# A change to a kernel

A Trainium2 kernel in Tile. Each change is traced through the code before it is run; then its result is given, and at the end why.

## The inputs

From the reference program:

~~~python
D_MODEL = 1024
BATCH = 1
SEQ = 256
DEPTH = 1
N_META = 16
BLOCK = 128
PAD_FRONT = BLOCK - N_META
HEAD_DIM = 64
FOX_HEADS = 8
SWA_Q_HEADS = 8
SWA_KV_HEADS = 2
WINDOW = 128
N_BUCKETS = 32
MAX_DISTANCE = 128
D_FF = 2816
EPS = 1e-6
NEG = -1e30
FORGET_BIAS_INIT = 2.0
FOX_W = FOX_HEADS * HEAD_DIM
SWA_QW = SWA_Q_HEADS * HEAD_DIM
SWA_KVW = SWA_KV_HEADS * HEAD_DIM
D_IN = 3 * FOX_W + FOX_HEADS + SWA_QW + 2 * SWA_KVW + 2 * D_MODEL
DEPTH_2 = 2
N_MIXERS = 2
N_A = (DEPTH_2 + 1) // 2
N_B = DEPTH_2 // 2
CHUNK = 128
A_WIDTH = D_MODEL
A_GROUPS = 8
A_GROUP_DIM = A_WIDTH // A_GROUPS
N_HEADS = 8
HEAD_DIM_2 = D_MODEL // N_HEADS // 2
V_HEAD_DIM = 2 * HEAD_DIM_2
QK_WIDTH = N_HEADS * 2 * HEAD_DIM_2
V_WIDTH = N_HEADS * V_HEAD_DIM
Q_BLOCK = 128
ROT_DIM = HEAD_DIM_2 // 4
ROPE_THETA = 500000.0
D_FF_2 = 4 * D_MODEL
PLE_DIM = 256
MAX_POS_OFFSET = 4096
RMS_EPS = 1e-6
LN_EPS = 1e-5
SUBLN_EPS = 1e-5
_drawn_inputs = setup_inputs
def setup_inputs(seed=0):
    out = dict(first_inputs(seed))
    for name, value in second_inputs(seed + 1).items():
        if name != "x":
            out[name + "_2"] = value
    return out
def setup_inputs(seed=0):
    import zlib
    import numpy as np
    out = dict(_drawn_inputs(seed))
    spreads = {}
    factors = {'forget_bias': 28.88,
     'fox_q_norm': 3.124,
     'fox_k_norm': 3.106,
     'swa_q_norm': 5.824,
     'swa_k_norm': 6.53,
     'swa_sinks': 8.0,
     'g_ple_pre_2': 4.957,
     'a_ln_g_2': 3.549,
     'a_ln_b_2': 7.77,
     'b_lam_q1_2': 8.0,
     'b_lam_k1_2': 4.471,
     'b_lam_q2_2': 8.0,
     'b_subln_g_2': 2.701,
     'ple_b_gate_2': 25.636}
    for name, (base, spread) in spreads.items():
        noise = np.random.default_rng([zlib.crc32(name.encode()), seed]).standard_normal(out[name].shape)
        drawn = base * np.exp(spread * noise) if base else spread * noise
        out[name] = __import__('jax').numpy.asarray(drawn.astype(out[name].dtype))
    for name, factor in factors.items():
        out[name] = (out[name] * factor).astype(out[name].dtype)
    return out
~~~

## The kernel

This version passes the check below. Parts that the changes do not touch are left out, as marked.

~~~python
import math
from collections import deque
from contextlib import ExitStack
import numpy as np
import concourse.bass as bass
import concourse.tile as tile
from concourse import mybir
from concourse._compat import with_exitstack
F32 = mybir.dt.float32
F32R = mybir.dt.float32r
I32 = mybir.dt.int32
ACT = mybir.ActivationFunctionType
ALU = mybir.AluOpType
PSUM = bass.MemoryType.PSUM
D = 1024
KD = 8
T = 272
M0 = 16
S = 256
FF = 22
FF2 = 32
NEG = -1e30
EPS = 1e-6
# ... lines 24 to 26 left out
OHL = OH0 + OH1
# ... lines 28 to 47 left out
CC = {"ident": 0, "ones": 128, "bones": 256, "mask": 258, "tril": 530, "invf": 658, "sgn": 659, "end": 660}
def _constants():
# ... lines 50 to 59 left out
    rot = 16
# ... lines 61 to 65 left out
    oh = np.zeros((33, OHL), np.float32)
# ... lines 67 to 80 left out
def kernel_body(ctx, tc, hT_in, w_in_all, par_in, cst_in, oh_in, tab_in, pT_in, pos_in,
                           ln_in, wsT_in, out, plan, upto=99):
    nc = tc.nc
    PEe, V, A, G = nc.tensor, nc.vector, nc.scalar, nc.gpsimd
    perm = ctx.enter_context(tc.tile_pool(name="perm", bufs=1))
    wst_p = ctx.enter_context(tc.tile_pool(name="wst", bufs=1))
    whl_p = ctx.enter_context(tc.tile_pool(name="whl", bufs=1))
    big = ctx.enter_context(tc.tile_pool(name="big", bufs=1))
    tmp = ctx.enter_context(tc.tile_pool(name="tmp", bufs=2))
    ps_p = ctx.enter_context(tc.tile_pool(name="ps", bufs=1, space=PSUM))
    drm = ctx.enter_context(tc.tile_pool(name="drm", bufs=1, space=bass.MemoryType.DRAM))
    LOOK, NST = 3, 4
# ... lines 93 to 113 stand in the diff
        prep_hi(st["u"] + 1)
        prep_lo(st["u"])
        st["u"] += 1
    def need(u):
        while st["u"] <= u + LOOK:
            ahead()
    side = []
    def start(gen):
        s = [0, gen, False]
        side.append(s)
        return s
# ... lines 125 to 155 left out
    def mm3(ps, wh, wl, xh, xl, first, last):
        PEe.matmul(ps, lhsT=wh, rhs=xh, start=first, stop=False)
        PEe.matmul(ps, lhsT=wh, rhs=xl, start=False, stop=False)
        PEe.matmul(ps, lhsT=wl, rhs=xh, start=False, stop=last)
    def mmps():
        return ps_p.tile([128, 512], F32, name="mm", tag="mm", bufs=4)
    def aux(tag):
        return ps_p.tile([128, 512], F32, name="x" + tag, tag="x" + tag, bufs=2 if tag == "o" else 1)
    def gemm(name, groups, K, rhs, ncol, evac):
        for g in groups:
            ps = [mmps() if i < 4 else aux("o") for i in range(len(g))]
            for k in range(K):
                xh, xl = rhs(k)
# ... lines 169 to 178 stand in the diff
        return tmp.tile(shape, dt, name=name, tag=name, bufs=bufs)
    def ta(shape, name):
        return tmp.tile(shape, F32, name=name, tag="ring", bufs=6)
    cst = perm.tile([128, CC["end"]], F32, name="cst")
    par = perm.tile([128, PC["end"]], F32, name="par")
    hT = perm.tile([128, KD, T], F32, name="hT")
    xt = {}
    def C(name, n, p=128):
        return cst[0:p, CC[name]:CC[name] + n]
# ... lines 188 to 207 stand in the diff
    G.memset(nhalf, -0.5)
    def split_x(src, gcol, hi, lo):
        A.activation(out=hi, in_=src, func=ACT.Copy, scale=gcol)
        V.scalar_tensor_tensor(out=lo, in0=src, scalar=gcol, in1=hi.bitcast(F32), op0=ALU.mult, op1=ALU.subtract)
    def split(src, hi, lo):
        A.activation(out=hi, in_=src, func=ACT.Copy)
        V.tensor_tensor(out=lo, in0=src, in1=hi.bitcast(F32), op=ALU.subtract)
    class Sq:
# ... lines 216 to 222 stand in the diff
            self.s.append(s)
            self.last = s
            self.n += 1
        def accum(self, i):
            if 0 < i < 7:
                V.tensor_tensor(out=self.acc, in0=self.acc, in1=self.s[i], op=ALU.add)
        def add(self, src):
            self.square(src)
            self.accum(self.n - 1)
# ... lines 232 to 259 stand in the diff
            A.activation(out=R[:, 0:ncol], in_=rp[:, 0:ncol], func=ACT.Copy)
            res["R"] = R
    def new_x():
        xt["h"] = big.tile([128, KD, T], F32R, name="xh", tag="xh")
        xt["l"] = big.tile([128, KD, T], F32R, name="xl", tag="xl")
    def xr(c0, ncol):
        h, l = xt["h"], xt["l"]
        return lambda k: (h[:, k, c0:c0 + ncol], l[:, k, c0:c0 + ncol])
    def resid(c0, gnext, sq):
        def f(m, ps):
            h = hT[:, m, c0:]
            V.scalar_tensor_tensor(out=h, in0=ps, scalar=0.5, in1=h, op0=ALU.mult, op1=ALU.add)
            split_x(h, P(gnext, m), xt["h"][:, m, c0:], xt["l"][:, m, c0:])
            sq.add(h)
        return f
    def finish(c0=M0):
        for k in range(KD):
            nc.sync.dma_start(out=out[k * 128:(k + 1) * 128, :], in_=hT[:, k, c0:c0 + S])
# ... lines 278 to 298 stand in the diff
        pend = {}
        def evac(m, ps):
            drain(rg)
# ... lines 302 to 318 stand in the diff
        sq2 = Sq(ncol)
        gemm(tag + "_w_out", [[m] for m in range(KD)], FF,
             lambda k: (ah[k // per][:, k % per], al[k // per][:, k % per]), ncol, resid(c0, gnext, sq2))
        return sq2
# ... lines 323 to 352 stand in the diff
    V.tensor_copy(out=idr, in_=ident[0:16, 0:16])
    sel = perm.tile([16, 1024], F32R, name="sel")
    V.tensor_copy(out=sel.rearrange("p (c j) -> p c j", j=64), in_=ident[0:16, 0:16].unsqueeze(2).to_broadcast([16, 16, 64]))
    gq = perm.tile([128, 2], F32, name="gq")
    V.tensor_scalar(out=gq[:, 0:1], in0=P("fox_q_norm"), scalar1=0.125, scalar2=None, op0=ALU.mult)
    V.tensor_scalar(out=gq[:, 1:2], in0=P("swa_q_norm"), scalar1=0.125, scalar2=None, op0=ALU.mult)
    nsink = perm.tile([128, 8], F32, name="nsink")
    V.tensor_scalar(out=nsink, in0=P("swa_sinks", 0, 8), scalar1=-1.0, scalar2=None, op0=ALU.mult)
# ... lines 361 to 367 stand in the diff
        kn = s0[:, 0:1088].rearrange("p (k t) -> p k t", k=4)
        kbn = s0[:, 1088:1360]
        vbn = s0[:, 1360:1744].rearrange("p (k t) -> p k t", k=3)
        qn = slot(1, [128, 4, T], F32, "qn")
        vn = slot(2, [128, 3, 512], F32, "vn")
        gate = [slot(3, [128, 8, S], F32, "ga"), slot(4, [128, 8, S], F32, "gb")]
        of = slot(5, [128, 2, 4, S], F32R, "of")
        osw = slot(6, [128, 2, 4, S], F32R, "osw")
        sb = [slot(7, [128, 4, 416], F32, "sb"), big.tile([128, 4, 416], F32, name="sbf", tag="f")]
        qbn = big.tile([128, 4, T], F32, name="qbn", tag="ep")
        hnk = big.tile([16, 4, T], F32R, name="hnk", tag="pT")
        nck = hnk[0:8, 2:4]
        def evac_R(ps, out):
            V.tensor_tensor(out=out, in0=ps, in1=res["R"][:, T - ps.shape[1]:], op=ALU.mult)
        class HeadNorm:
            def __init__(self):
                self.dst, self.g, self.sp = [], [], None
            def add(self, ps, dst, gcol):
                drain(rg)
                evac_R(ps, dst)
                s = ta([128, T], "hsq")
                A.activation(out=s, in_=dst, func=ACT.Square)
                self.dst.append(dst)
                self.g.append(gcol)
                return start(self.stat(len(self.dst) - 1, s))
            def stat(self, i, s):
                yield 3 + 2 * (i % 4)
                if self.sp is None:
                    self.sp = aux("s")
                for b, (c0, n) in enumerate(TOK3):
                    o = self.rows * b + 2 * i
                    PEe.matmul(self.sp[0:n, o:o + 2], lhsT=s[:, c0:c0 + n], rhs=C("bones", 2), start=True, stop=True)
            def gen(self):
# ... lines 401 to 413 left out
                for i, (dst, g) in enumerate(zip(self.dst, self.g)):
                    pb = aux("o")
# ... lines 416 to 422 left out
        pend = []
        gemm("wk", [[0, 1, 2, 3]], KD, x, T, lambda m, ps: pend.append(hn.add(ps, kn[:, m], P("fox_k_norm"))))
        gemm("wq", [[m] for m in range(4)], KD, x, T, lambda m, ps: pend.append(hn.add(ps, qn[:, m], gq[:, 0:1])))
        for j in range(2):
            d, o = sb[j], ebr.offset + 4 * j * OHL
            for dst, off, step, n in ((d[:, :, 0:144], 127, 8 * OHL - 1, 144), (d[:, :, 144:160], 0, 8 * OHL, 16),
                                      (d[:, :, 160:416], OH0 + 127, 8 * OHL - 1, 256)):
                nc.sync.dma_start(out=dst, in_=bass.AP(ebr.tensor, o + off, [[step, 128], [OHL, 4], [1, n]]))
        pf = mmps()
        for k in range(KD):
            xh, xl = x(k)
            mm3(pf[0:8, 0:T], wfa[:, 0, 8 * k:8 * k + 8], wfa[:, 1, 8 * k:8 * k + 8], xh, xl, k == 0, k == KD - 1)
# ... lines 435 to 453 stand in the diff
        gemm("wqb", [[m] for m in range(4)], KD, x, T, lambda m, ps: pend.append(hn2.add(ps, qbn[:, m], gq[:, 1:2])))
        gemm("wkb", [[0]], KD, x, T, lambda m, ps: pend.append(hn2.add(ps, kbn, P("swa_k_norm"))))
        def v_gen(raw, dst, c0):
            yield 3
            pv = aux("t")
            for b, (t0, n) in enumerate(TOK3):
                PEe.transpose(pv[0:n, 128 * b:128 * b + 128], raw[:, t0:t0 + n], ident)
            A.activation(out=dst[:, 0:2, c0:c0 + 128], in_=pv[:, 0:256].rearrange("p (b c) -> p b c", b=2), func=ACT.Copy)
            A.activation(out=dst[0:16, 2, c0:c0 + 128], in_=pv[0:16, 256:384], func=ACT.Copy)
        def evac_v(dst):
            def f(m, ps):
                raw = big.tile([128, T], F32, name="raw", tag="sin" if m % 2 else "cos")
                evac_R(ps, raw)
                start(v_gen(raw, dst, 128 * m))
# ... lines 468 to 476 left out
        for h in range(8):
            r = slice(64 * (h % 2), 64 * (h % 2) + 64)
            heads.append((h, r, qn[r, h // 2], kn[r, h // 2], vn[:, :, 64 * h:64 * h + 64], None, of, h // 2, h % 2))
        for t in range(4):
            for j in range(2):
                r = slice(64 * j, 64 * j + 64)
                heads.append((t + 4 * j, r, qbn[r, t], kbn[r, :], vbn[:, :, 64 * j:64 * j + 64],
                              sb[j][:, t], osw, t, j))
        hs = {}
# ... lines 486 to 492 stand in the diff
                fb = ta([128, 416], "fb")
                V.tensor_tensor(out=fb[:, 0:144], in0=pb[:, 0:144], in1=C("mask", 272)[:, 128:272], op=ALU.add)
                V.tensor_tensor(out=fb[:, 144:416], in0=pb[:, 0:272], in1=C("mask", 272), op=ALU.add)
            else:
                fb = bias
            sc = aux("s")
            PEe.matmul(sc[:, 0:144], lhsT=q[:, 16:144], rhs=k[:, 0:144], start=True, stop=True)
            PEe.matmul(sc[:, 144:416], lhsT=q[:, 144:272], rhs=k, start=True, stop=True)
            n = ta([128, 418], "ns")
            p = ta([128, 418], "pr")
            mx = tt([128, 8], "mx")
            w = 0 if bias is None else 1
            if w:
                for c0 in (144, 417):
                    G.tensor_copy(out=n[:, c0:c0 + 1], in_=nsink[:, h:h + 1])
            for b, (o0, s0_, l) in enumerate(((0, 0, 144), (145, 144, 272))):
                V.tensor_tensor_reduce(out=n[:, o0:o0 + l], in0=sc[:, s0_:s0_ + l], in1=fb[:, s0_:s0_ + l], scale=-1.0,
                                       scalar=nsink[:, h:h + 1] if w else 3e38, op0=ALU.add, op1=ALU.min,
# ... lines 511 to 516 stand in the diff
                                op0=ALU.mult)
            hs[i] = p
        def at_c(i):
            j = heads[i][8]
            p = hs[i]
            if j == 0:
                hs["o"] = aux("o")
            po = hs["o"]
            pt = aux("t")
            PEe.transpose(pt[:, 0:128], p[:, 0:128], ident)
# ... lines 527 to 535 left out
        def at_e(i):
            h, r, q, k, v, bias, o, t, j = heads[i]
            pt, pc, po = hs.pop(i)
            o0, o1 = po[r, 0:128], po[r, 128:256]
            PEe.matmul(o0, lhsT=v[:, 0], rhs=pt[:, 0:128], start=True, stop=False)
            PEe.matmul(o0, lhsT=v[0:16, 1], rhs=pc[:, 0:128], start=False, stop=True)
            PEe.matmul(o1, lhsT=v[:, 0], rhs=pt[:, 128:256], start=True, stop=False)
            PEe.matmul(o1, lhsT=v[:, 1], rhs=pt[:, 256:384], start=False, stop=False)
            PEe.matmul(o1, lhsT=v[0:16, 2], rhs=pc[:, 128:256], start=False, stop=True)
            if j:
                split(po[:, 0:256], o[:, 0, t], o[:, 1, t])
# ... lines 547 to 560 stand in the diff
                t = tt([128, T], "t")[:, 0:S]
                evac_R(ps, t)
                A.activation(out=gate[g][:, m], in_=t, func=ACT.Tanh, scale=0.5)
            return f
        gemm("wga", [[m] for m in range(KD)], KD, xs, S, evac_gate(0))
        gemm("wgb", [[m] for m in range(KD)], KD, xs, S, evac_gate(1))
        yh = slot(0, [128, KD, S], F32R, "yh")
        yl = slot(1, [128, KD, S], F32R, "yl")
        yf = slot(2, [128, KD, S], F32, "yf")
# ... lines 570 to 581 left out
        sq2 = Sq(S)
        gemm("w_out", [[0, 1, 2, 3], [4], [5], [6], [7]], KD, lambda k: (yh[:, k], yl[:, k]), S, resid(M0, gnext, sq2))
        return sq2
    sq = mixer(sq, "ffn2_norm")
# ... lines 586 to 588 left out
    def late_loads():
        w = big.tile([128, 2, KD, 128], F32, name="wsb", tag="slot3")
        g = slot(7, [128, 2, D], F32, "lnb")
        G.dma_start(out=w[:, 0], in_=wsT_in.rearrange("p (g t) -> p g t", g=KD))
        G.dma_start(out=w[:, 1], in_=bass.AP(ln_in.tensor, ln_in.offset + 2 * D, [[0, 128], [128, KD], [1, 128]]))
        G.dma_start(out=g, in_=bass.AP(ln_in.tensor, ln_in.offset, [[0, 128], [D, 2], [1, D]]))
        V.tensor_tensor(out=w[:, 0], in0=w[:, 0], in1=C("tril", 128).unsqueeze(1).to_broadcast([128, KD, 128]), op=ALU.mult)
        pi = big.tile([128, S], I32, name="posi", tag="sin")
        G.dma_start(out=pi, in_=bass.AP(pos_in.tensor, pos_in.offset, [[0, 128], [1, S]]))
        late["pos"] = pi
        late["ws"], late["bs"], late["ln"] = w[:, 0], w[:, 1], g
    sq = swiglu("ffn2", S, sq, ("g_mix_pre", 0), late_loads)
    if upto == 3:
        return finish()
    FIRST4 = [[0, 1, 2, 3]] + [[m] for m in range(4, KD)]
# ... lines 604 to 637 stand in the diff
                    sq2.accum(i)
                    if m in (3, 5, 7):
                        ahead()
            return sq2
    def proj_tokens(name, m0, evac, rg):
        h, l = xt["h"], xt["l"]
        ps = {(f, b): mmps() for f in range(2) for b in range(2)}
        for k in range(KD):
# ... lines 646 to 653 left out
        drain(rg)
# ... lines 655 to 657 left out
    pl = {}
    def ple_load(i):
        raw = big.tile([128, 2, S], F32, name="praw", tag="praw")
        G.dma_start(out=raw, in_=pT_in[:, i * 2 * S:(i + 1) * 2 * S].rearrange("p (k t) -> p k t", k=2))
        pl["p"] = big.tile([128, 2, 2, S], F32R, name="pT", tag="pT")
        split(raw, pl["p"][:, 0], pl["p"][:, 1])
        pl["e"] = big.tile([128, KD, S], F32, name="ep", tag="ep")
    def ple_proj(i, ms):
        def evac(m, ps):
# ... lines 667 to 706 stand in the diff
        yl = slot(4, [128, KD, S], F32R, "gyl")
        ws, bs, ln = late["ws"], late["bs"], late["ln"]
        def evac_v(b, f, ps):
            A.activation(out=v[:, b, 512 * f:512 * f + 512], in_=ps, func=ACT.Gelu_apprx_tanh, scale=res["r"][:, b:b + 1])
        proj_tokens("a_w_in", 8, evac_v, rg)
        def layernorm():
            yield 2
            for b in range(2):
                st6 = tt([128, 2, 6], "bst")
# ... lines 716 to 721 left out
                yield 3
                V.tensor_scalar(out=v[:, b], in0=v[:, b], scalar1=mv[:, 0:1], scalar2=mv[:, 2:3], op0=ALU.subtract, op1=ALU.mult)
                yield 3
                V.tensor_tensor(out=v[:, b], in0=v[:, b], in1=ln[:, 0], op=ALU.mult)
                yield 3
                V.tensor_tensor(out=v[:, b], in0=v[:, b], in1=ln[:, 1], op=ALU.add)
                yield 3
        lg = start(layernorm())
        def spatial(g):
# ... lines 731 to 737 stand in the diff
            split(t, yh[:, g], yl[:, g])
        def evac_u(m, ps):
            t = tt([128, T], "t")[:, 0:S]
            V.tensor_tensor(out=t, in0=ps, in1=res["R"][:, 0:S], op=ALU.mult)
            A.activation(out=u[:, m], in_=t, func=ACT.Gelu_apprx_tanh)
            if m >= 5:
                drain(lg)
                spatial(m - 5)
# ... lines 746 to 755 stand in the diff
    def rotary_tables():
        pi = late["pos"]
        a, n, t = ta([128, S], "ra"), ta([128, S], "rn"), ta([128, S], "rt")
        yield 6
        V.tensor_copy(out=a, in_=pi)
        cos = big.tile([128, S], F32, name="cos", tag="cos")
        sin = big.tile([128, S], F32, name="sin", tag="sin")
        V.tensor_scalar(out=a, in0=a, scalar1=C("invf", 1), scalar2=None, op0=ALU.mult)
        V.tensor_scalar(out=n, in0=a, scalar1=1.0 / (2 * math.pi), scalar2=12582912.0, op0=ALU.mult, op1=ALU.add)
        V.tensor_scalar(out=n, in0=n, scalar1=12582912.0, scalar2=None, op0=ALU.subtract)
# ... lines 766 to 771 left out
        V.tensor_scalar(out=a, in0=a, scalar1=3.1415925, scalar2=-3.1415925, op0=ALU.min, op1=ALU.max)
        yield 6
        A.activation(out=sin, in_=a, func=ACT.Sin)
        A.activation(out=t, in_=a, func=ACT.Sin, scale=0.5)
        yield 6
        V.tensor_tensor(out=t, in0=t, in1=t, op=ALU.mult)
        V.tensor_scalar(out=cos, in0=t, scalar1=-2.0, scalar2=1.0, op0=ALU.mult, op1=ALU.add)
        V.tensor_scalar(out=sin, in0=sin, scalar1=C("sgn", 1), scalar2=None, op0=ALU.mult)
        rot["c"], rot["s"] = cos, sin
    sq = sqrelu(0, sq, lambda: start(rotary_tables()))
    if upto == 5:
        return finish()
    sq = ple(0, sq, ("g_mix_pre", 1))
# ... lines 785 to 791 stand in the diff
        def evac_v(b, f, ps):
            A.activation(out=v[:, b, 512 * f:512 * f + 512], in_=ps, func=ACT.Copy, scale=res["r"][:, b:b + 1])
        proj_tokens("qkv", 16, evac_v, rg)
        R = res["R"][:, 0:S]
        rc, rs = rot["c"], rot["s"]
        V.tensor_tensor(out=rc, in0=rc, in1=R, op=ALU.mult)
        V.tensor_tensor(out=rs, in0=rs, in1=R, op=ALU.mult)
        swap = list(range(8, 16)) + list(range(8)) + list(range(16, 32))
        def dt(i, shape, name):
            return big.tile(shape, F32, name=name, tag=f"slot{i}")
# ... lines 802 to 813 left out
        def head(h):
# ... lines 815 to 817 left out
            mx = tt([128, 16], "dmx")
            sc = [aux("s"), aux("t")]
            pr = []
            for c in range(2):
                r = slice(64 * c, 64 * c + 64)
                PEe.matmul(sc[c][:, 0:128], lhsT=q[r, 0:128], rhs=k[r, 0:128], start=True, stop=True)
                PEe.matmul(sc[c][:, 128:384], lhsT=q[r, 128:256], rhs=k[r, :], start=True, stop=True)
            for c in range(2):
                n = w[:, 512:896]
                p = w[:, 896 + 384 * c:1280 + 384 * c]
                for b, (c0, l, mk) in enumerate(((0, 128, C("mask", 272)[:, 144:272]), (128, 256, C("mask", 272)[:, 16:272]))):
                    i = 2 * b + c
                    V.tensor_tensor_reduce(out=n[:, c0:c0 + l], in0=sc[c][:, c0:c0 + l], in1=mk, scale=-0.125, scalar=3e38,
                                           op0=ALU.add, op1=ALU.min, accum_out=mx[:, i:i + 1])
# ... lines 832 to 844 stand in the diff
            at = pr[1]
            A.activation(out=at, in_=pt[:, 0:384], func=ACT.Copy)
            yield 3
            po = aux("o")
            vh = lambda b: v[:, b, 128 * h:128 * h + 128]
# ... lines 850 to 856 stand in the diff
            V.tensor_scalar(out=mx[:, 12:14], in0=mx[:, 12:14], scalar1=1.0 / 128, scalar2=1e-5, op0=ALU.mult, op1=ALU.add)
            G.tensor_tensor(out=mx[:, 12:14], in0=mx[:, 12:14], in1=nhalf[:, 0:2], op=ALU.pow)
            for b in range(2):
                A.activation(out=o[:, 128 * b:128 * b + 128], in_=po[:, 128 * b:128 * b + 128], func=ACT.Copy,
                             scale=mx[:, 12 + b:13 + b])
            yield 6
            for b in range(2):
                PEe.transpose(po[:, 256 + 128 * b:384 + 128 * b], o[:, 128 * b:128 * b + 128], ident)
            split_x(po[:, 256:512], rot["g"], oh_[:, h], ol_[:, h])
# ... lines 866 to 876 stand in the diff
    sq = sqrelu(1, sq, lambda: None)
    if upto == 8:
        return finish()
    ple(1, sq, None)
def _pack(inputs, plan, n_units):
    w = {}
    f = lambda n: np.asarray(inputs[n])
    w["ffn1_w_in"], w["ffn1_w_out"] = f("ffn1_w_in")[0], f("ffn1_w_out")[0]
# ... lines 885 to 922 left out
    hT = h.T.reshape(8, 128, T).transpose(1, 0, 2).reshape(128, 8 * T)
# ... lines 924 to 926 left out
    cst, oh = _constants()
# ... lines 928 to 949 left out
~~~

## The check

Each version is built for the chip and then run in the instruction-level simulator with its race detector on. The run must end, and the outputs must be finite and agree with the reference within bounds. A version can fail by a data race, a semaphore race, a deadlock, NaN or inf, wrong values, a read of memory that it has not written, or a refusal by the build. The simulator fills memory that was never written with NaN and refuses most reads of bytes that still belong to an earlier tile. Tile gives a tile its slot at its first write; tiles of one tag take their slots in the order in which the code first writes them, while other ready work may be reordered; a deadlock over slots is found when the kernel is built.

## Change 1, to the kernel above

~~~diff
--- before.py
+++ after.py
@@ -93,21 +93,27 @@
     n_units = (w_in_all.shape[0] // 128)
     st = {"u": 0, "b": 0}
     stage, whi, wlo = {}, {}, {}
-    def load(u):
+    def parts(n):
+        return [slice(i * 1024 // n, (i + 1) * 1024 // n) for i in range(n)]
+    def load(u, n=1):
         if u >= n_units:
             return
         t = wst_p.tile([128, 1024], F32, name="ws", tag="ws", bufs=NST)
-        nc.sync.dma_start(out=t, in_=w_in_all[u * 128:(u + 1) * 128, :])
+        for c in parts(n):
+            nc.sync.dma_start(out=t[:, c], in_=w_in_all[u * 128:(u + 1) * 128, c])
         stage[u] = t
-    def prep_hi(u):
+    def prep_hi(u, n=1):
         if u < n_units:
             h = whl_p.tile([128, 1024], F32R, name="wh", tag="wh", bufs=LOOK + 3)
-            A.activation(out=h, in_=stage[u], func=ACT.Copy)
+            for c in parts(n):
+                A.activation(out=h[:, c], in_=stage[u][:, c], func=ACT.Copy)
             whi[u] = h
-    def prep_lo(u):
+    def prep_lo(u, n=1):
         if u < n_units:
             l = whl_p.tile([128, 1024], F32R, name="wl", tag="wl", bufs=LOOK + 2)
-            V.tensor_tensor(out=l, in0=stage.pop(u), in1=whi[u].bitcast(F32), op=ALU.subtract)
+            s = stage.pop(u)
+            for c in parts(n):
+                V.tensor_tensor(out=l[:, c], in0=s[:, c], in1=whi[u][:, c].bitcast(F32), op=ALU.subtract)
             wlo[u] = l
             load(u + NST)
     def ahead():
@@ -169,10 +175,11 @@
                 for i, m in enumerate(g):
                     wh, wl = block(name, k, m)
                     mm3(ps[i][:, 0:ncol], wh, wl, xh, xl, k == 0, k == K - 1)
-            rest = [evac(m, ps[i][:, 0:ncol]) for i, m in enumerate(g)]
-            for f in rest:
-                if callable(f):
-                    f()
+            stages = [evac(m, ps[i][:, 0:ncol]) or [] for i, m in enumerate(g)]
+            for j in range(max(len(x) for x in stages)):
+                for x in stages:
+                    if j < len(x):
+                        x[j]()
     def slot(i, shape, dt, name):
         return big.tile(shape, dt, name=name, tag=f"slot{i}")
     def tt(shape, name, dt=F32, bufs=2):
@@ -188,20 +195,16 @@
     def P(name, j=0, n=1, p=128):
         return par[0:p, PC[name] + j:PC[name] + j + n]
     hv = hT_in.rearrange("p (k t) -> p k t", k=KD)
+    nc.sync.dma_start(out=hT[:, 0:2], in_=hv[:, 0:2])
     nc.scalar.dma_start(out=par, in_=par_in)
-    nc.sync.dma_start(out=hT[:, 0:2], in_=hv[:, 0:2])
-    load(0)
-    nc.scalar.dma_start(out=hT[:, 2:4], in_=hv[:, 2:4])
+    load(0, 2)
+    nc.sync.dma_start(out=hT[:, 2:4], in_=hv[:, 2:4])
     load(1)
-    nc.scalar.dma_start(out=hT[:, 4:8], in_=hv[:, 4:8])
-    for u in range(2, NST):
+    nc.sync.dma_start(out=hT[:, 4:8], in_=hv[:, 4:8])
+    load(2)
+    nc.sync.dma_start(out=cst, in_=cst_in)
+    for u in range(3, NST):
         load(u)
-    nc.gpsimd.dma_start(out=cst, in_=cst_in)
-    oh = big.tile([33, OHL], F32, name="oh", tag="f")
-    tab = tmp.tile([33, 8], F32, name="tab", tag="tab", bufs=1)
-    nc.gpsimd.memset(tab[32:33, :], NEG)
-    nc.gpsimd.dma_start(out=oh, in_=oh_in)
-    nc.gpsimd.dma_start(out=tab[0:32, :], in_=tab_in)
     ident = C("ident", 128)
     ones = C("ones", 128)
     nhalf = perm.tile([128, 32], F32, name="nhalf")
@@ -216,7 +219,7 @@
         def __init__(self, ncol):
             self.n, self.ncol, self.s = 0, ncol, []
         def square(self, src):
-            s = tt([128, self.ncol], "acc" if self.n == 0 else "sq", bufs=2)
+            s = tt([128, self.ncol], "acc" if self.n == 0 else "sq", bufs=2 if self.n == 0 else 4)
             A.activation(out=s, in_=src, func=ACT.Square)
             if self.n == 0:
                 self.acc = s
@@ -232,28 +235,34 @@
     res = {}
     def norm_gen(sq, ncol, eps, waits, copy=True):
         toks = TOK3 if ncol == T else TOK2
-        nb = len(toks)
         if waits[0]:
             yield waits[0]
-        sp = aux("t")
-        for b, (c0, n) in enumerate(toks):
-            PEe.matmul(sp[0:n, b:b + 1], lhsT=sq.acc[:, c0:c0 + n], rhs=ones[:, 0:1], start=True, stop=False)
-            PEe.matmul(sp[0:n, b:b + 1], lhsT=sq.last[:, c0:c0 + n], rhs=ones[:, 0:1], start=False, stop=True)
-        r = tt([128, 4], "r")
-        V.tensor_scalar(out=r[:, 0:2], in0=sp[:, 0:2], scalar1=1.0 / D, scalar2=eps, op0=ALU.mult, op1=ALU.add)
-        G.tensor_tensor(out=r[:, 0:2], in0=r[:, 0:2], in1=nhalf[:, 0:2], op=ALU.pow)
-        if nb == 3:
-            V.tensor_scalar(out=r[0:16, 2:3], in0=sp[0:16, 2:3], scalar1=1.0 / D, scalar2=eps, op0=ALU.mult, op1=ALU.add)
-            G.tensor_tensor(out=r[0:16, 2:3], in0=r[0:16, 2:3], in1=nhalf[0:16, 0:1], op=ALU.pow)
-        dg = ta([128, 3, 128], "dg")
-        for b, (c0, n) in enumerate(toks):
-            V.tensor_scalar(out=dg[0:n, b, 0:n], in0=ident[0:n, 0:n], scalar1=r[0:n, b:b + 1], scalar2=None, op0=ALU.mult)
-        res["r"] = r
+        sa, sb = aux("t"), aux("s")
+        st = [sa[:, 0:1], sb[:, 0:1], sb[:, 1:2]]
+        def stat(b, src, first, last):
+            c0, n = toks[b]
+            PEe.matmul(st[b][0:n], lhsT=src[:, c0:c0 + n], rhs=ones[:, 0:1], start=first, stop=last)
+        stat(0, sq.acc, True, False)
+        stat(1, sq.acc, True, False)
         if waits[1]:
             yield waits[1]
+        r = tt([128, 4], "r")
+        stat(0, sq.last, False, True)
+        stat(1, sq.last, False, True)
+        if ncol == T:
+            stat(2, sq.acc, True, False)
+            stat(2, sq.last, False, True)
+        for b, (c0, n) in enumerate(toks):
+            V.tensor_scalar(out=r[0:n, b:b + 1], in0=st[b][0:n], scalar1=1.0 / D, scalar2=eps, op0=ALU.mult, op1=ALU.add)
+        G.tensor_tensor(out=r[:, 0:2], in0=r[:, 0:2], in1=nhalf[:, 0:2], op=ALU.pow)
+        if ncol == T:
+            G.tensor_tensor(out=r[0:16, 2:3], in0=r[0:16, 2:3], in1=nhalf[0:16, 0:1], op=ALU.pow)
+        res["r"] = r
+        if waits[2]:
+            yield waits[2]
         rp = aux("t")
         for b, (c0, n) in enumerate(toks):
-            PEe.matmul(rp[:, c0:c0 + n], lhsT=ones[0:n, :], rhs=dg[0:n, b, 0:n], start=True, stop=True)
+            PEe.matmul(rp[:, c0:c0 + n], lhsT=r[0:n, b:b + 1].to_broadcast([n, 128]), rhs=ident[0:n, 0:n], start=True, stop=True)
         res["Rp"] = rp
         if copy:
             R = tt([128, T], "R")
@@ -278,21 +287,26 @@
     sch = ctx.enter_context(tc.manual_schedule())
     new_x()
     sq = Sq(T)
-    for k in range(KD):
+    def first_x(k):
         split_x(hT[:, k], P("ffn1_norm", k), xt["h"][:, k], xt["l"][:, k])
+    first_x(0)
+    prep_hi(0, 2)
+    prep_lo(0, 2)
+    first_x(1)
+    st["u"] = 1
+    for k in range(2, KD):
+        first_x(k)
+        sq.add(hT[:, k - 2])
         if k % 2:
-            if k == 1:
-                prep_hi(0)
-            if k // 2 + 1 <= LOOK:
-                prep_hi(k // 2 + 1)
+            prep_hi(k // 2)
             if k // 2 < LOOK:
                 prep_lo(k // 2)
                 st["u"] += 1
-    for k in range(KD):
+    for k in range(KD - 2, KD):
         sq.add(hT[:, k])
     def swiglu(tag, ncol, sq, gnext, after):
         c0 = T - ncol
-        rg = start(norm_gen(sq, ncol, EPS, (12, 8)))
+        rg = start(norm_gen(sq, ncol, EPS, (42, 1, 4)))
         per = 7 if ncol == T else 8
         ah = [slot(i, [128, per, ncol], F32R, "ah") for i in range((FF + per - 1) // per)]
         al = [slot(4 + i, [128, per, ncol], F32R, "al") for i in range((FF + per - 1) // per)]
@@ -302,17 +316,14 @@
             R = res["R"][:, 0:ncol]
             t = ta([128, T], "t")[:, 0:ncol]
             V.tensor_tensor(out=t, in0=ps, in1=R, op=ALU.mult)
-            def rest():
-                if m < FF:
-                    s = tt([128, T], "s")[:, 0:ncol]
-                    A.activation(out=s, in_=t, func=ACT.Silu)
-                    pend[m] = s
-                else:
-                    j = m - FF
-                    V.tensor_tensor(out=t, in0=t, in1=pend.pop(j), op=ALU.mult)
-                    split(t, ah[j // per][:, j % per], al[j // per][:, j % per])
-            return rest
-        gemm(tag + "_w_in", [[0, FF, 1, FF + 1]] + [[m] for j in range(2, FF) for m in (j, FF + j)],
+            if m < FF:
+                pend[m] = t
+                return [lambda: A.activation(out=t, in_=t, func=ACT.Silu)]
+            j = m - FF
+            def product():
+                V.tensor_tensor(out=t, in0=t, in1=pend.pop(j), op=ALU.mult)
+            return [lambda: None, product, lambda: split(t, ah[j // per][:, j % per], al[j // per][:, j % per])]
+        gemm(tag + "_w_in", [[0, FF, 1, FF + 1, 2, FF + 2]] + [[m] for j in range(3, FF) for m in (j, FF + j)],
              KD, xr(c0, ncol), ncol, evac)
         after()
         new_x()
@@ -323,30 +334,35 @@
     ebd = drm.tile([8, OHL], F32, name="ebd")
     ebr = drm.tile([128, 8 * OHL], F32, name="ebr")
     def bias_vectors():
+        oh = big.tile([33, OHL], F32, name="oh", tag="f")
+        tab = tmp.tile([33, 8], F32, name="tab", tag="tab", bufs=1)
+        G.memset(tab[32:33, :], NEG)
+        G.dma_start(out=oh, in_=oh_in)
+        G.dma_start(out=tab[0:32, :], in_=tab_in)
+        lq = tt([64, 2], "lq", bufs=1)
+        V.tensor_tensor(out=lq, in0=P("lam_q", 0, 2, 64), in1=P("lam_k", 0, 2, 64), op=ALU.mult)
+        yield 24
         e = big.tile([8, OHL], F32, name="eb", tag="ep")
         for c0, n in ((0, OH0), (OH0, OH1)):
             ps = aux("t")
             PEe.matmul(ps[0:8, 0:n], lhsT=tab, rhs=oh[:, c0:c0 + n], start=True, stop=True)
             A.activation(out=e[:, c0:c0 + n], in_=ps[0:8, 0:n], func=ACT.Copy)
+            yield 3
         G.dma_start(out=ebd, in_=e)
         G.dma_start(out=ebr, in_=bass.AP(ebd.tensor, ebd.offset, [[0, 128], [1, 8 * OHL]]))
-    rot = {}
-    def lam_gain():
-        lq = tt([64, 2], "lq", bufs=1)
-        V.tensor_tensor(out=lq, in0=P("lam_q", 0, 2, 64), in1=P("lam_k", 0, 2, 64), op=ALU.mult)
         ps = aux("t")
         PEe.matmul(ps[:, 0:2], lhsT=ones[0:64, :], rhs=lq, start=True, stop=True)
+        yield 3
         le = tt([128, 2], "le", bufs=1)
         A.activation(out=le, in_=ps[:, 0:2], func=ACT.Exp)
+        yield 8
         lam = perm.tile([128, 2], F32, name="lam")
         V.tensor_tensor(out=lam[:, 0:1], in0=le[:, 0:1], in1=le[:, 1:2], op=ALU.subtract)
         V.tensor_scalar(out=lam[:, 0:1], in0=lam[:, 0:1], scalar1=LAMBDA_INIT, scalar2=None, op0=ALU.add)
         V.tensor_scalar(out=lam[:, 1:2], in0=P("subln_g"), scalar1=1.0 - LAMBDA_INIT, scalar2=None, op0=ALU.mult)
         rot["lam"], rot["g"] = lam[:, 0:1], lam[:, 1:2]
-    def early():
-        bias_vectors()
-        lam_gain()
-    sq = swiglu("ffn1", T, sq, "mix_norm", early)
+    rot = {}
+    sq = swiglu("ffn1", T, sq, "mix_norm", lambda: start(bias_vectors()))
     if upto == 1:
         return finish()
     idr = perm.tile([16, 16], F32R, name="idr")
@@ -361,7 +377,7 @@
     wfa = perm.tile([128, 2, 64], F32R, name="wfa")
     split(P("w_fa", 0, 64), wfa[:, 0], wfa[:, 1])
     def mixer(sq, gnext):
-        rg = start(norm_gen(sq, T, EPS, (14, 6)))
+        rg = start(norm_gen(sq, T, EPS, (24, 2, 5)))
         x = xr(0, T)
         xs = xr(M0, S)
         s0 = big.tile([128, 1744], F32, name="s0", tag="slot0")
@@ -435,19 +451,25 @@
         for g in pend:
             drain(g)
         hg = start(hn.gen())
-        z = ta([8, T], "fz")
-        V.tensor_tensor(out=z, in0=pf[0:8, 0:T], in1=res["R"][0:8, :], op=ALU.mult)
-        V.tensor_scalar(out=z, in0=z, scalar1=P("forget_bias", 0, 1, 8), scalar2=None, op0=ALU.add)
-        e = ta([8, T], "fe")
-        V.scalar_tensor_tensor(out=e, in0=z, scalar=-1.0, in1=z, op0=ALU.mult, op1=ALU.min)
-        A.activation(out=e, in_=e, func=ACT.Exp)
-        V.tensor_scalar(out=e, in0=e, scalar1=1.0, scalar2=None, op0=ALU.add)
-        A.activation(out=e, in_=e, func=ACT.Ln)
-        V.scalar_tensor_tensor(out=e, in0=z, scalar=0.0, in1=e, op0=ALU.min, op1=ALU.subtract)
-        c = ta([8, T], "fc")
-        V.tensor_tensor_scan(out=c, data0=ones[0:8, 0:1].to_broadcast([8, T]), data1=e, initial=0.0, op0=ALU.mult, op1=ALU.add)
-        V.tensor_scalar(out=c, in0=c, scalar1=-1.0, scalar2=None, op0=ALU.mult)
-        split(c, nck[:, 0], nck[:, 1])
+        def forget():
+            z = ta([8, T], "fz")
+            V.tensor_tensor(out=z, in0=pf[0:8, 0:T], in1=res["R"][0:8, :], op=ALU.mult)
+            V.tensor_scalar(out=z, in0=z, scalar1=P("forget_bias", 0, 1, 8), scalar2=None, op0=ALU.add)
+            e = ta([8, T], "fe")
+            V.scalar_tensor_tensor(out=e, in0=z, scalar=-1.0, in1=z, op0=ALU.mult, op1=ALU.min)
+            yield 2
+            A.activation(out=e, in_=e, func=ACT.Exp)
+            yield 2
+            V.tensor_scalar(out=e, in0=e, scalar1=1.0, scalar2=None, op0=ALU.add)
+            A.activation(out=e, in_=e, func=ACT.Ln)
+            yield 2
+            V.scalar_tensor_tensor(out=e, in0=z, scalar=0.0, in1=e, op0=ALU.min, op1=ALU.subtract)
+            c = ta([8, T], "fc")
+            V.tensor_tensor_scan(out=c, data0=ones[0:8, 0:1].to_broadcast([8, T]), data1=e, initial=0.0, op0=ALU.mult, op1=ALU.add)
+            yield 2
+            V.tensor_scalar(out=c, in0=c, scalar1=-1.0, scalar2=None, op0=ALU.mult)
+            split(c, nck[:, 0], nck[:, 1])
+        start(forget())
         hn2 = HeadNorm()
         hn2.rows = 10
         pend = []
@@ -486,7 +508,7 @@
         def at_a(i):
             h, r, q, k, v, bias, o, t, j = heads[i]
             if bias is None:
-                pb = aux("t")
+                pb = mmps()
                 e8 = idr[0:8, h:h + 1].to_broadcast([8, 128])
                 PEe.matmul(pb[:, 0:T], lhsT=e8, rhs=nck[:, 0], start=True, stop=False)
                 PEe.matmul(pb[:, 0:T], lhsT=e8, rhs=nck[:, 1], start=False, stop=True)
@@ -511,6 +533,9 @@
                                        accum_out=mx[:, b:b + 1])
                 A.activation(out=p[:, o0:o0 + l + w], in_=n[:, o0:o0 + l + w], func=ACT.Exp, scale=-1.0,
                              bias=mx[:, b:b + 1], accum_out=mx[:, 2 + b:3 + b])
+            hs[i] = (p, mx)
+        def at_b(i):
+            p, mx = hs[i]
             V.reciprocal(out=mx[:, 4:6], in_=mx[:, 2:4])
             for b, (o0, l) in enumerate(((0, 144), (145, 272))):
                 V.tensor_scalar(out=p[:, o0:o0 + l], in0=p[:, o0:o0 + l], scalar1=mx[:, 4 + b:5 + b], scalar2=None,
@@ -547,14 +572,17 @@
         def attn_gen():
             at_a(0)
             yield 4
+            at_b(0)
             for i in range(16):
                 if i < 15:
                     at_a(i + 1)
                     yield 2
                 at_c(i)
                 yield 3
+                if i < 15:
+                    at_b(i + 1)
                 at_e(i)
-                yield 2
+                yield 3
         ag = start(attn_gen())
         def evac_gate(g):
             def f(m, ps):
@@ -604,34 +632,38 @@
     FIRST6 = [[0, 1, 2, 3, 4, 5]] + [[m] for m in range(6, KD)]
     hs_ = hT[:, :, M0:]
     class Post:
-        def __init__(self):
+        def __init__(self, gpost):
+            self.g = gpost
             self.f = big.tile([128, KD, S], F32, name="f", tag="f")
             self.sq = Sq(S)
         def evac(self, m, ps):
             self.sq.add(ps)
-            A.activation(out=self.f[:, m], in_=ps, func=ACT.Copy)
-        def finish(self, gpost, gnext, filler=None):
-            rg = start(norm_gen(self.sq, S, EPS, (3, 4) if filler else (0, 0), False))
+            A.activation(out=self.f[:, m], in_=ps, func=ACT.Copy, scale=P(self.g, m))
+        def finish(self, gnext, filler=None):
+            rg = start(norm_gen(self.sq, S, EPS, (1, 2, 3) if filler else (0, 0, 0), False))
             if filler:
                 filler()
             drain(rg)
             R = res["Rp"][:, 0:S]
-            sq2 = None
-            if gnext:
-                new_x()
-                sq2 = Sq(S)
+            if not gnext:
+                for m in range(0, KD, 2):
+                    t = slot(m // 2, [128, 2, S], F32, "t2")
+                    h = hs_[:, m:m + 2]
+                    V.tensor_tensor(out=t, in0=self.f[:, m:m + 2], in1=R.unsqueeze(1).to_broadcast([128, 2, S]), op=ALU.mult)
+                    V.tensor_tensor(out=h, in0=h, in1=t, op=ALU.add)
+                    nc.sync.dma_start(out=out[m * 128:(m + 2) * 128, :].rearrange("(a p) t -> p a t", p=128), in_=h)
+                return None
+            new_x()
+            sq2 = Sq(S)
             for m in range(KD + 1):
                 if m < KD:
                     t = tt([128, T], "t")[:, 0:S]
                     h = hs_[:, m]
-                    V.scalar_tensor_tensor(out=t, in0=self.f[:, m], scalar=P(gpost, m), in1=R, op0=ALU.mult, op1=ALU.mult)
+                    V.tensor_tensor(out=t, in0=self.f[:, m], in1=R, op=ALU.mult)
                     V.tensor_tensor(out=h, in0=h, in1=t, op=ALU.add)
-                    if gnext:
-                        A.activation(out=xt["h"][:, m, M0:], in_=h, func=ACT.Copy, scale=P(gnext, m))
-                        sq2.square(h)
-                    else:
-                        nc.sync.dma_start(out=out[m * 128:(m + 1) * 128, :], in_=h)
-                if gnext and m:
+                    A.activation(out=xt["h"][:, m, M0:], in_=h, func=ACT.Copy, scale=P(gnext, m))
+                    sq2.square(h)
+                if m:
                     i = m - 1
                     V.scalar_tensor_tensor(out=xt["l"][:, i, M0:], in0=hs_[:, i], scalar=P(gnext, i),
                                            in1=xt["h"][:, i, M0:].bitcast(F32), op0=ALU.mult, op1=ALU.subtract)
@@ -667,40 +699,38 @@
             A.activation(out=pl["e"][:, m], in_=ps, func=ACT.Copy)
         gemm(("proj", i), [[m] for m in ms], 2, lambda k: (pl["p"][:, 0, k], pl["p"][:, 1, k]), S, evac)
     def ple(i, sq, gnext):
-        rg = start(norm_gen(sq, S, EPS, (43, 5)))
-        po = Post()
+        rg = start(norm_gen(sq, S, EPS, (29, 1, 4)))
+        po = Post(("g_ple_post", i))
         def evac(m, ps):
             drain(rg)
             t = ta([128, T], "t")[:, 0:S]
             V.tensor_tensor(out=t, in0=ps, in1=res["R"][:, 0:S], op=ALU.mult)
-            def rest():
-                s = tt([128, T], "s")[:, 0:S]
-                A.activation(out=s, in_=t, func=ACT.Sigmoid, bias=P(("ple_b_gate", i), m))
-                V.tensor_tensor(out=po.f[:, m], in0=s, in1=pl["e"][:, m], op=ALU.mult)
-                po.sq.add(po.f[:, m])
-            return rest
-        gemm(("pgate", i), FIRST6, KD, xr(M0, S), S, evac)
-        return po.finish(("g_ple_post", i), gnext)
+            def product():
+                V.tensor_tensor(out=t, in0=t, in1=pl["e"][:, m], op=ALU.mult)
+                po.sq.square(t)
+            def keep():
+                A.activation(out=po.f[:, m], in_=t, func=ACT.Copy, scale=P(("g_ple_post", i), m))
+                po.sq.accum(m)
+            return [lambda: A.activation(out=t, in_=t, func=ACT.Sigmoid, bias=P(("ple_b_gate", i), m)), product, keep]
+        gemm(("pgate", i), FIRST4, KD, xr(M0, S), S, evac)
+        return po.finish(gnext)
     def sqrelu(i, sq, after):
-        rg = start(norm_gen(sq, S, EPS, (43, 5)))
+        rg = start(norm_gen(sq, S, EPS, (43, 1, 4)))
         ah = [slot(j, [128, 8, S], F32R, "rh") for j in range(4)]
         al = [slot(4 + j, [128, 8, S], F32R, "rl") for j in range(4)]
         def evac(m, ps):
             drain(rg)
             t = ta([128, T], "t")[:, 0:S]
             V.scalar_tensor_tensor(out=t, in0=ps, scalar=0.0, in1=res["R"][:, 0:S], op0=ALU.max, op1=ALU.mult)
-            def rest():
-                s = tt([128, T], "s")[:, 0:S]
-                A.activation(out=s, in_=t, func=ACT.Square)
-                split(s, ah[m // 8][:, m % 8], al[m // 8][:, m % 8])
-            return rest
+            return [lambda: A.activation(out=t, in_=t, func=ACT.Square),
+                    lambda: split(t, ah[m // 8][:, m % 8], al[m // 8][:, m % 8])]
         gemm(("up", i), [[0, 1, 2, 3, 4, 5]] + [[m] for m in range(6, FF2)], KD, xr(M0, S), S, evac)
         after()
-        po = Post()
+        po = Post(("g_ffn_post", i))
         gemm(("down", i), [[m] for m in range(KD)], FF2, lambda k: (ah[k // 8][:, k % 8], al[k // 8][:, k % 8]), S, po.evac)
-        return po.finish(("g_ffn_post", i), ("g_ple_pre", i), lambda: ple_proj(i, range(4, 8)))
+        return po.finish(("g_ple_pre", i), lambda: ple_proj(i, range(4, 8)))
     def gmlp(sq):
-        rg = start(norm_gen(sq, S, EPS, (15, 2)))
+        rg = start(norm_gen(sq, S, EPS, (15, 1, 1)))
         v = slot(1, [128, 2, D], F32, "gv")
         u = slot(0, [128, KD, S], F32, "gu")
         yh = slot(2, [128, KD, S], F32R, "gyh")
@@ -731,7 +761,7 @@
             ps = aux("o")
             for b in range(2):
                 PEe.matmul(ps[:, 128 * b:128 * b + 128], lhsT=v[:, b, 128 * g:128 * g + 128], rhs=ws[:, g], start=True, stop=True)
-            t = tt([128, T], "s")[:, 0:S]
+            t = ta([128, T], "s")[:, 0:S]
             V.tensor_tensor(out=t.rearrange("p (b c) -> p b c", b=2), in0=ps[:, 0:S].rearrange("p (b c) -> p b c", b=2),
                             in1=bs[:, g].unsqueeze(1).to_broadcast([128, 2, 128]), op=ALU.add)
             V.tensor_tensor(out=t, in0=t, in1=u[:, g], op=ALU.mult)
@@ -746,10 +776,10 @@
         gemm("a_w_in", [[m] for m in range(KD)], KD, xr(M0, S), S, evac_u)
         for g in range(3, KD):
             spatial(g)
-        po = Post()
+        po = Post(("g_mix_post", 0))
         gemm("a_w_out", FIRST4, KD, lambda k: (yh[:, k], yl[:, k]), S, po.evac)
         ple_load(0)
-        return po.finish(("g_mix_post", 0), ("g_ffn_pre", 0), lambda: ple_proj(0, range(4)))
+        return po.finish(("g_ffn_pre", 0), lambda: ple_proj(0, range(4)))
     sq = gmlp(sq)
     if upto == 4:
         return finish()
@@ -785,7 +815,7 @@
     if upto == 6:
         return finish()
     def diff(sq):
-        rg = start(norm_gen(sq, S, EPS, (15, 2)))
+        rg = start(norm_gen(sq, S, EPS, (15, 1, 1)))
         v = slot(0, [128, 2, D], F32, "dv")
         oh_ = slot(1, [128, KD, S], F32R, "doh")
         ol_ = slot(2, [128, KD, S], F32R, "dol")
@@ -832,13 +862,16 @@
                     A.activation(out=p[:, c0:c0 + l], in_=n[:, c0:c0 + l], func=ACT.Exp, scale=-1.0, bias=mx[:, i:i + 1],
                                  accum_out=mx[:, 4 + i:5 + i])
                 pr.append(p)
+            yield 6
             V.reciprocal(out=mx[:, 8:12], in_=mx[:, 4:8])
+            V.tensor_scalar(out=mx[:, 8:12].rearrange("p (b c) -> p b c", c=2)[:, :, 1], in0=mx[:, 8:12].rearrange("p (b c) -> p b c", c=2)[:, :, 1],
+                            scalar1=rot["lam"], scalar2=None, op0=ALU.mult)
             for b, (c0, l) in enumerate(((0, 128), (128, 256))):
-                V.tensor_scalar(out=pr[1][:, c0:c0 + l], in0=pr[1][:, c0:c0 + l], scalar1=mx[:, 9 + 2 * b:10 + 2 * b],
-                                scalar2=rot["lam"], op0=ALU.mult, op1=ALU.mult)
+                A.activation(out=pr[1][:, c0:c0 + l], in_=pr[1][:, c0:c0 + l], func=ACT.Copy, scale=mx[:, 9 + 2 * b:10 + 2 * b])
+            for b, (c0, l) in enumerate(((0, 128), (128, 256))):
                 V.scalar_tensor_tensor(out=pr[0][:, c0:c0 + l], in0=pr[0][:, c0:c0 + l], scalar=mx[:, 8 + 2 * b:9 + 2 * b],
                                        in1=pr[1][:, c0:c0 + l], op0=ALU.mult, op1=ALU.subtract)
-            yield 10
+            yield 5
             pt = aux("o")
             for j in range(3):
                 PEe.transpose(pt[:, 128 * j:128 * j + 128], pr[0][:, 128 * j:128 * j + 128], ident)
@@ -850,7 +883,7 @@
             PEe.matmul(po[:, 0:128], lhsT=at[:, 0:128], rhs=vh(0), start=True, stop=True)
             PEe.matmul(po[:, 128:256], lhsT=at[:, 128:256], rhs=vh(0), start=True, stop=False)
             PEe.matmul(po[:, 128:256], lhsT=at[:, 256:384], rhs=vh(1), start=False, stop=True)
-            o = tt([128, T], "s")[:, 0:S]
+            o = ta([128, T], "s")[:, 0:S]
             for b in range(2):
                 A.activation(out=o[:, 128 * b:128 * b + 128], in_=po[:, 128 * b:128 * b + 128], func=ACT.Square,
                              accum_out=mx[:, 12 + b:13 + b])
@@ -866,11 +899,11 @@
         for h in range(KD):
             gemm("qkv", [[h], [8 + h]], KD, xr(M0, S), S, evac_qk)
             start(head(h))
-        po = Post()
+        po = Post(("g_mix_post", 1))
         ple_load(1)
         gemm("w_o", FIRST4, KD, lambda k: (oh_[:, k], ol_[:, k]), S, po.evac)
         drain()
-        return po.finish(("g_mix_post", 1), ("g_ffn_pre", 1), lambda: ple_proj(1, range(4)))
+        return po.finish(("g_ffn_pre", 1), lambda: ple_proj(1, range(4)))
     sq = diff(sq)
     if upto == 7:
         return finish()
~~~

### Trace

1. Hunks in order.
- `parts`, `load(u, n)`, `prep_hi`, `prep_lo`: halves of tiles on tags ws, wh, wl.
- `gemm`: `evac` returns a list of stages, run round by round.
- Start-up DMAs: hT pieces and cst move to the sync queue; oh and tab loads move out.
- `Sq`: tag sq goes from 2 to 4 buffers.
- `norm_gen`: statistics in banks t and s, three waits, no `dg`, broadcast `r` as stationary operand.
- First-x loop: new order of prep, split and squares.
- `swiglu`: first group of six blocks; in-place Silu on ring tiles.
- `bias_vectors`: a generator that takes in `lam_gain`.
- Mixer: `forget` generator, `pb` on tag mm, `at_b` split off, longer yields.
- `Post`: post gain folded into f; last output in pairs through slot0..3.
- `ple`, `sqrelu`, `spatial`, `diff`: staged ring tiles and new waits.

2. Start-up counters. `first_x(0); prep_hi(0, 2); prep_lo(0, 2)` writes columns 0:512 and 512:1024 of wh and wl; `prep_lo(0)` ends in `load(4)`, which reuses ws slot 0 after its last reader. `st["u"] = 1`. At k=3: hi(1), lo(1), u=2. At k=5: hi(2), lo(2), u=3. At k=7: hi(3), and `3 < LOOK` is false. The end state is hi 0..3, lo 0..2, u=3. The next `ahead()` does hi(4), lo(3), and `stage[4]` exists. Squares: k=2..7 adds 0..5, then 6 and 7. All eight are in order, with `last` = s[7].

3. Is any constant read before it is loaded? `ones` and `ident` are read first in `norm_gen`, written by `nc.sync.dma_start(out=cst, in_=cst_in)`. It is a tile write, so Tile supplies the wait. `par` is still loaded before `P("ffn1_norm", k)`.

4. `norm_gen` in PSUM. Two groups stay open across a yield: `stat(0, sq.acc, True, False)` in sa (bank t) and `stat(1, ...)` in sb (bank s). The Trainium skill warns that a second start in one bank and quadrant clears the bits of an open group. The third group, `st[2] = sb[:, 1:2]`, shares sb, but it starts only after `stat(1, sq.last, False, True)` has closed group 1. It clears bits and not data, so column 0 keeps its sum. V then reads 128, 128 and 16 rows; `r[:, 0:2]` is whole before `pow`.

5. The broadcast: `lhsT=r[0:n, b:b+1].to_broadcast([n, 128])`, `rhs=ident[0:n, 0:n]` gives out[p, j] = r[j] on 128 partitions, the value `dg` gave. Shapes [n,128] and [n,n] with n=128 or 16 agree. A zero-step stationary operand already runs as `e8`. `res["r"]` is set before the users in `proj_tokens`.

6. Can another generator take t or s while sa and sb are open? With one slot each, an interposed tile would wait for a read coded later. In ffn1, `bias_vectors` starts only in `after()`, behind `drain(rg)` in `evac`. Its t tiles come in w_out, with 22×8 = 176 block steps against about 24+3+3+3+8 waits, so it ends before the mixer's norm. `HeadNorm.stat` takes s after `drain(rg)` in `add`. In `Post.finish` the filler `ple_proj` uses mm only, and `Rp` in t is consumed before the next norm. No interposition is found.

7. `gemm` stages. `resid`, `Post.evac`, `evac_gate` and the append lambdas return None, hence `or []`. For swiglu's [0,22,1,23,2,24], round 0 is Silu for 0,1,2; round 1 is `product`, after the `pend` entries exist; round 2 is the split. Six `ta` tiles fill the six ring slots; the seventh is written in the next gemm, after all three products are coded. Singles give Silu in block j and the product in block 22+j. PSUM: four mm plus two o for the six outputs, t and s for the norm: eight banks.

8. Space: "sq" grows by 2×1088 bytes, while the printed users of tag "s" (2×1088) all moved to the ring. The ring's maximum stays 418×4 bytes. There is no net growth.

9. `bias_vectors`: oh (tag f) and eb (tag ep) are written before the mixer's sbf and qbn of those tags. `rot = {}` runs before the generator's first step. The memset of partition 32 and the DMAs are as before.

10. `forget`: is nck late, or the ring blocked? It takes about 8 ticks; wqb alone gives 32, far before `attn_gen`. z reads pf in its first step, before mm rotates back. z, e and c hold three slots and hsq of wqb block 0 comes about tick 8. Ring use inside `hn.gen` is left out, which stays a small doubt.

11. Attention. `at_a(0)`, `at_b(0)`, then for i: `at_a(i+1)`, `at_c(i)`, `at_b(i+1)`, `at_e(i)`. So `hs[i]` is the plain p at `at_c(i)`: for i=0 from the first `at_b`, for i=8 from trip 7, for i=15 from trip 14. mx has two buffers, and `at_b(i+1)` precedes `at_a(i+2)`. Ring: fb, ns, pr per fox head; pr2's write is coded after `at_c(0)` has read pr0, so pr0's slot can come free for it. `pb = mmps()` is read at once by two V adds, and a gemm holds one mm. The generator now needs about 130 ticks against 128 in the gates; the drain of `ag` would be in lines left out.

12. `Post` and `ple`. f = gain·y and the norm is taken over y, so f·R equals the old product. In `ple`, FIRST4 gives squares m=0..3 into acc and three sq buffers, then accum 1..3 in `keep`; four buffers suffice. The final path: `t = slot(m // 2, [128, 2, S], ...)`, over slots whose sqrelu tiles are finished; R is the single PSUM operand. The DMA rows (m..m+2)·128 cover all 1024.

13. `diff` head: `mx[:, 8:12]` viewed as (b, c) at c=1 is columns 9 and 11, scaled by lam, then ACT scales pr[1] and V subtracts. Same arithmetic. `o` on the ring lives 6 ticks, under one 8-block gemm; `evac_qk` is left out. The delay rises from 10 to 11 ticks, with mx on two buffers and about 16 ticks per head.

14. Weighing. No printed line gives a certain fault. The riskiest new access is the pair of open sums in banks t and s, closed by `drain(rg)` and by group 2 starting after group 1 stopped. The remaining risk is slot order in hidden generator lines. The forecast is that the version passes.

Verdict before the run: it passes the check (chance of passing: 82 in 100).

### Result

The version passed the check.

## Why change 1 passed

A near version deadlocked:

~~~text
DeadlockException: Deadlock detected!
Tile xo_338 (needed by I-341, InstMatmult from kernel.py::242) is waiting for a slot of tag 'xo' (without tag= or offset=, a tile's tag is its name) of pool 'ps' (bufs=2); all of that tag's slots are held by xo_172, xo_173.
Tile ws_404 (needed by I-405, InstDMACopy from kernel.py::103) is waiting for a slot of tag 'ws' (without tag= or offset=, a tile's tag is its name) of pool 'wst' (bufs=4); all of that tag's slots are held by ws_238, ws_268, ws_298, ws_328.
If the tiles on a line above must be live at the same time, raise bufs= for their tag or give some of them another tag.
  line 971, in kernel: nc, plan = _build([(a.shape, a.dtype) for a in arrs])
[cut]
~~~

From that version to this one:

~~~diff
--- before.py
+++ after.py
@@ -238,14 +238,21 @@
         if waits[0]:
             yield waits[0]
-        st = [aux("t"), aux("s")] + ([aux("o")] if ncol == T else [])
-        for b, (c0, n) in enumerate(toks):
-            PEe.matmul(st[b][0:n, 0:1], lhsT=sq.acc[:, c0:c0 + n], rhs=ones[:, 0:1], start=True, stop=False)
+        sa, sb = aux("t"), aux("s")
+        st = [sa[:, 0:1], sb[:, 0:1], sb[:, 1:2]]
+        def stat(b, src, first, last):
+            c0, n = toks[b]
+            PEe.matmul(st[b][0:n], lhsT=src[:, c0:c0 + n], rhs=ones[:, 0:1], start=first, stop=last)
+        stat(0, sq.acc, True, False)
+        stat(1, sq.acc, True, False)
         if waits[1]:
             yield waits[1]
         r = tt([128, 4], "r")
+        stat(0, sq.last, False, True)
+        stat(1, sq.last, False, True)
+        if ncol == T:
+            stat(2, sq.acc, True, False)
+            stat(2, sq.last, False, True)
         for b, (c0, n) in enumerate(toks):
-            PEe.matmul(st[b][0:n, 0:1], lhsT=sq.last[:, c0:c0 + n], rhs=ones[:, 0:1], start=False, stop=True)
-        for b, (c0, n) in enumerate(toks):
-            V.tensor_scalar(out=r[0:n, b:b + 1], in0=st[b][0:n, 0:1], scalar1=1.0 / D, scalar2=eps, op0=ALU.mult, op1=ALU.add)
+            V.tensor_scalar(out=r[0:n, b:b + 1], in0=st[b][0:n], scalar1=1.0 / D, scalar2=eps, op0=ALU.mult, op1=ALU.add)
         G.tensor_tensor(out=r[:, 0:2], in0=r[:, 0:2], in1=nhalf[:, 0:2], op=ALU.pow)
         if ncol == T:
~~~

The easiest break was PSUM slots in `ffn1`. The first group `[0, FF, 1, FF + 1, 2, FF + 2]` takes four `mm` tiles and both `o` tiles (`bufs=2`). They free only through `evac`, which begins with `drain(rg)`. Thus everything the norm needs must come from tags the open group does not hold.

`sa, sb = aux("t"), aux("s")` does that. The third sum sits in `sb[:, 1:2]`. Its start clears written bits in `sb`'s bank, which by the Trainium skill's PSUM page leaves data alone. `stat(1, sq.last, False, True)` has already closed the neighbour, so column 0 survives.

The near version had `[aux("o")] if ncol == T`. The norm's first wait, 42, falls inside the group's 6×8 = 48 block steps, after both `o` tiles were written. The message shows `xo_338`, needed by `InstMatmult`, waiting while `xo_172` and `xo_173` hold both slots: these are likely the group's fifth and sixth outputs. Their evacuation needs the norm, and the norm needs their slot. The `ws` line likely follows from the stalled matmuls. The rule comes from the code and the message.

On a chip. No chip run of this version is shown, and a pass in the simulator leaves that open.

The trace in hindsight. Steps 4 and 7 decided it: the third sum lies in `sb`, and "four mm plus two o for the six outputs, t and s for the norm" makes 4+2+1+1 = 8 banks. Neither states that a norm tile on `o` would deadlock behind `drain(rg)`; step 6 tested only other generators on t and s.

Step 7: "the seventh is written in the next gemm" is false. It comes with the next group, `[3]`, of the same `gemm` call; the products are still coded first, so the conclusion stands.

Other counts hold: 176, 41, 130 against 128, 11, 16. Steps 10, 11 and 13 rested partly on left-out lines; the pass settles their doubts for the checker.

To carry over. When a gemm group is widened to hold every slot of a PSUM tag until its evacuation, check that nothing the evacuation drains first, here the norm generator, asks for a tile of that tag.
